# Modulated block with latent attention, depthwise convolution and a gated feed-forward

A Trainium2 kernel in Tile, and a series of changes to it. Each change is traced through the code, then its result is given.

The kernel runs one block on 512 tokens of width 1024, channels on the 128 partitions. Weights and activations are split into a high and a low fp32r part, and `mm3` forms a product with three matmuls into PSUM. A prologue builds the normalised input `hx` and interleaves the generator `fill` with the latent projections, while `nxt_w` splits prefetched weights into `ws`. The loop over eight heads computes scores, prepares the next head, attends, and spreads the depthwise taps over PE (`tap_group`) and DVE (`line`); gates, projections and the feed-forward follow. Dependencies come from tile accesses, and a tile takes its slot at its first write: long-lived results share the 58 slots of tag `act`, tag `x` has four PSUM buffers, and `wh` and `wl` have six each.

## The inputs

The reference program's inputs, by name, type and shape:

~~~text
x: float32 [1, 512, 1024]
c: float32 [1, 1024]
ctx: float32 [1, 256, 1024]
c_ctx: float32 [1024]
w_mod: float32 [1, 1024, 6144]
b_mod: float32 [1, 6144]
g_mix: float32 [1, 1024]
g_ffn: float32 [1, 1024]
w_in: float32 [1, 1024, 4800]
g_q: float32 [1, 384]
g_kv: float32 [1, 256]
w_uq: float32 [1, 384, 1536]
w_ukv: float32 [1, 256, 2048]
w_o_mla: float32 [1, 1024, 1024]
w_dw: float32 [1, 31, 1024]
b_dw: float32 [1, 1024]
ln_g: float32 [1, 1024]
ln_b: float32 [1, 1024]
w_pw: float32 [1, 1024, 1024]
w_out: float32 [1, 1024, 1024]
w_13: float32 [1, 1024, 5632]
w_2: float32 [1, 2816, 1024]
g_final: float32 [1024]
~~~

## The kernel

This version passes the check below. Parts that the changes do not touch are left out, as marked.

~~~python
import itertools
from contextlib import ExitStack, contextmanager
import numpy as np
import concourse.bass as bass
import concourse.tile as tile
from concourse import mybir
from concourse._compat import with_exitstack
F32 = mybir.dt.float32
F32R = mybir.dt.float32r
AF = mybir.ActivationFunctionType
ALU = mybir.AluOpType
AX = mybir.AxisListType
ET = mybir.EngineType
PSUM = bass.MemoryType.PSUM
P = 128
D = 1024
KD = D // P
S = 512
C = 256
H = 8
TAPS = 31
PAD = TAPS // 2
FF = 2816
KF = FF // P
EPS = 1e-6
WB = 512
NB0 = 2
NB1 = 7
W_BUFS = 6
MODS = (3, 3, 3)
MCOLS = (2, 4, 7)
UPAD = 544
UW = 520
HW = 258
WARM = (34,)
EARLY = 3
DV = (0, 2, 5)
STAPS, PTAPS, KTAPS = 1, 2, 1
GATES = {6: (0,), 7: (1, 2)}
SCALE = (128 + 64) ** -0.5
VEC = {}
_off = 0
for _n, _w in (("cs", 16), ("b_mod", 48), ("g_mix", 8), ("g_ffn", 8), ("g_q", 3), ("g_kv", 2),
               ("b_dw", 8), ("ln_g", 8), ("ln_b", 8), ("g_final", 8)):
    VEC[_n] = (_off, _off + _w)
    _off += _w
NVEC = _off
@with_exitstack
def block_kernel(ctx: ExitStack, tc: tile.TileContext, I, out):
    nc = tc.nc
    pe, act, dve, pool, sp = nc.tensor, nc.scalar, nc.vector, nc.gpsimd, nc.sync
    cp = ctx.enter_context(tc.tile_pool(name="cp", bufs=1))
    wp = ctx.enter_context(tc.tile_pool(name="wp", bufs=3))
    ap = ctx.enter_context(tc.tile_pool(name="ap", bufs=58))
    tp = ctx.enter_context(tc.tile_pool(name="tp", bufs=3))
    sm = ctx.enter_context(tc.tile_pool(name="sm", bufs=4))
    bp = ctx.enter_context(tc.tile_pool(name="bp", bufs=4))
    pp = ctx.enter_context(tc.tile_pool(name="pp", bufs=1, space=PSUM))
    dp = ctx.enter_context(tc.tile_pool(name="dp", bufs=1, space=bass.MemoryType.DRAM))
    spill = [dp.tile([P, S], F32, name=f"spill{i}") for i in range(EARLY)]
    gate_ws = [None] * EARLY
    count = [0]
    def nm(s):
        count[0] += 1
        return f"{s}{count[0]}"
    @contextmanager
    def later(offset):
        tc.cur_priority += offset
        yield
        tc.cur_priority -= offset
    def slot(dt=F32, n=512):
        return ap.tile([P, n], dt, tag="act", name=nm("a"))
    def temp(n=512, dt=F32):
        return tp.tile([P, n], dt, tag="tmp", name=nm("t"))
    def small(n, tag="sm"):
        return sm.tile([P, n], F32, tag=f"{tag}{n}", name=nm("s"))
    def pair():
        return (bp.tile([P, 512], F32R, tag="ph", name=nm("ph"), bufs=3),
                bp.tile([P, 512], F32R, tag="pl", name=nm("pl"), bufs=3))
    def split_scaled(src, hi, lo):
        act.activation(hi, src, AF.Copy, scale=SCALE)
        dve.scalar_tensor_tensor(out=lo, in0=src, scalar=SCALE, in1=hi.bitcast(F32), op0=ALU.mult, op1=ALU.subtract)
    def split(src, hi, lo):
        act.copy(hi, src)
        dve.tensor_tensor(out=lo, in0=src, in1=hi.bitcast(F32), op=ALU.subtract)
    def load_w(src, n=1024):
        raw = wp.tile([P, n], F32, tag="wr", name=nm("wr"))
        sp.dma_start(out=raw, in_=src)
        return raw
    def w_slots(n):
        return tuple([wp.tile([P, WB], F32R, tag=t, name=nm(t), bufs=W_BUFS)[:, 0:min(WB, n - a)] for a in range(0, n, WB)]
                     for t in ("wh", "wl"))
    def wc(tiles, o, n=P):
        return tiles[o // WB][:, o % WB:o % WB + n]
    def w_hi(w, raw):
        for i, h in enumerate(w[0]):
            act.copy(h, raw[:, i * WB:i * WB + h.shape[-1]])
    def w_lo(w, raw, eng=None):
        for i, (h, l) in enumerate(zip(*w)):
            (eng or dve).tensor_tensor(out=l, in0=raw[:, i * WB:i * WB + h.shape[-1]], in1=h.bitcast(F32), op=ALU.subtract)
    def split_w(raw, n=1024, eng=None):
        w = w_slots(n)
        w_hi(w, raw)
        w_lo(w, raw, eng)
        return w
    def wtile(src, n=1024):
        return split_w(load_w(src, n), n)
    def mm3(ps, wh, wl, ah, al, first, last):
        pe.matmul(ps, lhsT=wh, rhs=ah, start=first, stop=False)
        pe.matmul(ps, lhsT=wh, rhs=al, start=False, stop=False)
        pe.matmul(ps, lhsT=wl, rhs=ah, start=False, stop=last)
    def gemm(ps, w, acts, sl=slice(None)):
        wh, wl = w
        n = len(acts)
        for k, (ah, al) in enumerate(acts):
            mm3(ps, wc(wh, k * P), wc(wl, k * P), ah[:, sl], al[:, sl], k == 0, k == n - 1)
    vec = cp.tile([P, NVEC], F32, name="vec")
    wd = cp.tile([P, len(DV), 32], F32, name="wd")
    sp.dma_start(out=vec, in_=I["vec"])
    sp.dma_start(out=wd, in_=I["w_dwc"])
    cst = cp.tile([P, 1152], F32, name="cst")
    ident, cos_t, sin_t = cst[:, 0:128], cst[:, 128:640], cst[:, 640:1152]
    stackr = cp.tile([P, 512], F32R, name="stackr")
    def v(name, i=None, n=1):
        a, b = VEC[name]
        return vec[:, a:b] if i is None else vec[:, a + i:a + i + n]
    ones = cp.tile([P, P], F32, name="ones")
    dve.memset(ones, 1.0)
    mhalf = cp.tile([P, 4], F32, name="mhalf")
    dve.memset(mhalf, -0.5)
    sc = cp.tile([P, 16], F32, name="sc")
    act.activation(sc, vec[:, 0:16], AF.Silu)
    bm1 = cp.tile([P, 16], F32, name="bm1")
    dve.tensor_scalar(out=bm1[:, 0:8], in0=v("b_mod", 8, 8), scalar1=1.0, scalar2=None, op0=ALU.add)
    dve.tensor_scalar(out=bm1[:, 8:16], in0=v("b_mod", 32, 8), scalar1=1.0, scalar2=None, op0=ALU.add)
    modc = cp.tile([P, 32], F32, name="modc")
    def rstd_cols(ps, n, nb):
        var = small(nb, "var")
        dve.tensor_scalar(out=var, in0=ps, scalar1=1.0 / n, scalar2=EPS, op0=ALU.mult, op1=ALU.add)
        r = small(nb, "rst")
        pool.tensor_tensor(out=r, in0=var, in1=mhalf[:, 0:nb], op=ALU.pow)
        return r
    def spread(r, nb, psp):
        dg = temp(nb * P)
        dve.tensor_tensor(
            out=dg.rearrange("p (b j) -> p b j", b=nb),
            in0=ident.unsqueeze(1).to_broadcast([P, nb, P]),
            in1=r.unsqueeze(2).to_broadcast([P, nb, P]), op=ALU.mult)
        bc = psp(nb * P)
        pe.matmul(bc, lhsT=ones, rhs=dg, start=True, stop=True)
        return bc
    def colsum(ps, sq, nb, first, last):
        for b in range(nb):
            pe.matmul(ps[:, b:b + 1], lhsT=sq[:, b * P:(b + 1) * P], rhs=ones[:, 0:1],
                      start=first and b == 0, stop=last and b == nb - 1)
    def ps_x(n=512):
        return pp.tile([P, 512], F32, tag="x", name=nm("px"), bufs=4)[:, 0:n]
    def ps_s():
        return pp.tile([P, 1024], F32, tag="s", name=nm("ps"), bufs=2)
    hx = [(slot(F32R), slot(F32R)) for _ in range(KD)]
    def wide():
        return bp.tile([P, 768], F32, tag="p", name=nm("p"))
    def mod_steps(c, after, acc):
        acc += [slot(), slot()]
        for kc in range(8):
            for e in range(2):
                md = wide()[:, 0:512]
                dve.tensor_copy(out=md[:, 0:1], in_=after[:, 0:1])
                sp.dma_start(out=md, in_=I["w_mod25"][c, kc, :, e * 512:e * 512 + 512])
                if kc:
                    dve.scalar_tensor_tensor(out=acc[e], in0=md, scalar=sc[:, 2 * kc:2 * kc + 1], in1=acc[e], op0=ALU.mult, op1=ALU.add)
                else:
                    dve.tensor_scalar(out=acc[e], in0=md, scalar1=sc[:, 2 * kc:2 * kc + 1], scalar2=None, op0=ALU.mult)
                yield
    def mod_chunk(c, after):
        acc = []
        pump(mod_steps(c, after, acc), 99)
        return acc
    def mod_cols(c, acc):
        ps = ps_x(8)
        for i in range(8):
            pe.matmul(ps[:, i:i + 1], lhsT=acc[i // 4][:, (i % 4) * P:(i % 4 + 1) * P], rhs=ones[:, 0:1], start=True, stop=True)
        col = modc[:, c * 8:c * 8 + 8]
        dve.tensor_tensor(out=col, in0=ps, in1=bm1[:, 8:16] if c == 2 else v("b_mod", 16 + c * 8, 8), op=ALU.add)
        if c == 0:
            dve.tensor_scalar(out=col, in0=col, scalar1=0.5, scalar2=None, op0=ALU.mult)
        elif c == 2:
            dve.tensor_tensor(out=col, in0=col, in1=v("g_ffn", 0, 8), op=ALU.mult)
    xs, mods, wq, hcs = [], [], [], []
    def md_tile():
        return bp.tile([P, 2 * UW], F32, tag="ur", name=nm("md"), bufs=4)[:, 0:D]
    def pads(tag):
        return bp.tile([P, 2, UPAD], F32R, tag=tag, name=nm(tag), bufs=1)
    def row_tile(j):
        t = pads(("u", "y")[j]).bitcast(F32).rearrange("p a b -> p (a b)")[:, 0:D]
        sp.dma_start(out=t, in_=I["crow"][:, j * D:j * D + D])
        return t
    def load_md(k):
        t = md_tile()
        sp.dma_start(out=t, in_=I["w_mod1"][k])
        return t
    def load_mod(k):
        t = [slot() for _ in range(2)]
        for j in range(2):
            sp.dma_start(out=t[j], in_=I["w_mod0"][k, :, 512 * j:512 * j + 512])
        mods.append((t, load_md(k)))
        t = wide()[:, 0:384]
        sp.dma_start(out=t, in_=I["w_kv"][k])
        wq.append(t)
# ... lines 210 to 212 left out
    def row_dot(md, row, col):
        dve.scalar_tensor_tensor(out=md, in0=md, scalar=1.0, in1=row, op0=ALU.mult, op1=ALU.mult, accum_out=col)
    mod_s = cp.tile([P, 32], F32, name="mod_s")
    def shift_dots(k):
        ps = tiny(2)
        for kc in range(8):
            pe.matmul(ps, lhsT=mods[k][0][kc // 4][:, (kc % 4) * P:(kc % 4 + 1) * P], rhs=sc[:, 2 * kc:2 * kc + 2],
                      start=kc == 0, stop=kc == 7)
        act.copy(mod_s[:, 2 * k:2 * k + 2], ps)
    def scale_dot(k):
        row_dot(mods[k][1], crow, mod_s[:, 16 + k:17 + k])
    def warm(n):
        ps = tiny(P)
        for _ in range(n):
            pe.matmul(ps, lhsT=ones, rhs=ones, start=True, stop=True)
    def shift_scale(k):
        ss = small(2, "ss")
        act.activation(ss[:, 0:1], mod_s[:, 2 * k:2 * k + 1], AF.Identity, bias=v("b_mod", k))
        dve.tensor_scalar(out=ss[:, 1:2], in0=mod_s[:, 16 + k:17 + k], scalar1=bm1[:, k:k + 1], scalar2=v("g_mix", k),
                          op0=ALU.add, op1=ALU.mult)
        return ss
    def pump(it, n):
        for _ in range(n):
            if next(it, it) is it:
                break
    kva, qa, kvac, cw = [], [], [], []
    conv, o_t = [None] * KD, [None] * H
    def mm_steps(ps, w, acts):
        wh, wl = w
        n = len(acts)
        for k, (ah, al) in enumerate(acts):
            a_, b_ = wc(wh, k * P), wc(wl, k * P)
            for i, (l, r) in enumerate(((a_, ah), (a_, al), (b_, ah))):
                pe.matmul(ps, lhsT=l, rhs=r, start=k == 0 and i == 0, stop=k == n - 1 and i == 2)
                yield
    def conv_steps(i, wg=None, wa=None):
        u = None if i in DV else pads("u")
        yield u
        ps = ps_x()
        yield from mm_steps(ps, wg() if wg else wtile(I["w_in"][3 + KD + i]), hx)
        sg = temp()
        act.activation(sg, ps, AF.Tanh, scale=0.5)
        ps = ps_x()
        yield from mm_steps(ps, wa() if wa else wtile(I["w_in"][3 + i]), hx)
        if i in DV:
            if not ys:
                ys.append(pads("y").bitcast(F32))
            u = ys[0][:, DV.index(i) % 2]
            if DV.index(i) < 2:
                pool.memset(u[:, 0:PAD], 0.0)
                pool.memset(u[:, PAD + S:], 0.0)
            dve.scalar_tensor_tensor(out=sg, in0=sg, scalar=1.0, in1=ps, op0=ALU.add, op1=ALU.mult)
            act.activation(u[:, PAD:PAD + S], sg, AF.Copy, scale=0.5)
            line.append(dve_taps(i, u))
            return
        pool.memset(u[:, :, 0:PAD].bitcast(F32), 0.0)
        pool.memset(u[:, :, PAD + S:].bitcast(F32), 0.0)
        dve.scalar_tensor_tensor(out=sg, in0=sg, scalar=1.0, in1=ps, op0=ALU.add, op1=ALU.mult)
        split(sg, u[:, 0, PAD:PAD + S], u[:, 1, PAD:PAD + S])
    ys, line = [], []
    def dve_taps(i, u):
        n = DV.index(i)
        a = slot()
        conv[i] = a
        for t in range(TAPS):
            w = wd[:, n, t:t + 1]
            if t == 0:
                dve.tensor_scalar(out=a, in0=u[:, 0:S], scalar1=w, scalar2=v("b_dw", i), op0=ALU.mult, op1=ALU.add)
            else:
                dve.scalar_tensor_tensor(out=a, in0=u[:, t:t + S], scalar=w, in1=a, op0=ALU.mult, op1=ALU.add)
            yield
    def taps(n):
        for _ in range(n):
            while line and next(line[0], line) is line:
                line.pop(0)
    def tap_rows(u, g):
        ur = bp.tile([P, 2, UW], F32R, tag="ur", name=nm("ur"), bufs=4)
        for s_ in range(4):
            pool.dma_start(out=ur[32 * s_:32 * s_ + 32].bitcast(F32), in_=u[32 * g:32 * g + 32, :, 8 * s_:8 * s_ + UW].bitcast(F32))
        return ur
    def tap_group(w, ur, g, parts):
        ps = ps_s()
        for q in range(2):
            dst = ps[:, q * 512:q * 512 + HW]
            for m in range(2):
                o = (2 * g + m) * P
                x = 4 * m + HW * q
                mm3(dst, wc(w[0], o), wc(w[1], o), ur[:, 0, x:x + HW], ur[:, 1, x:x + HW], m == 0, m == 1)
        e = bp.tile([P, 2 * HW], F32, tag="e", name=nm("e"), bufs=2)
        act.activation(e.rearrange("p (q n) -> p q n", q=2), ps.rearrange("p (q n) -> p q n", q=2)[:, :, 0:HW], AF.Copy, scale=0.5)
        for j in range(4):
            pool.dma_start(out=parts[j][32 * g:32 * g + 32, :], in_=e[32 * j:32 * j + 32, j:j + S])
    def tap_sum(i, parts):
        a = parts[0]
        conv[i] = a
        dve.scalar_tensor_tensor(out=a, in0=parts[1], scalar=v("b_dw", i), in1=a, op0=ALU.add, op1=ALU.add)
        for t in parts[2:]:
            dve.tensor_tensor(out=a, in0=a, in1=t, op=ALU.add)
    def evac(ps, n=512):
        h, l = slot(F32R), slot(F32R)
        split(ps, h, l)
        return h, l
    vt = {}
    def prep_v(wh, wl, g):
        tiles = []
        for j in range(3):
            ps = ps_x()
            for b in range(2):
                tb = 2 * j + b
                for k in range(2):
                    ah, al = kva[k] if tb < 4 else kvac[k]
                    o = (tb if tb < 4 else tb - 4) * P
                    dst = ps[:, b * 256:(b + 1) * 256]
                    rh, rl = wc(wh, k * 256, 256), wc(wl, k * 256, 256)
                    pe.matmul(dst, lhsT=ah[:, o:o + P], rhs=rh, start=k == 0, stop=False)
                    pe.matmul(dst, lhsT=ah[:, o:o + P], rhs=rl, start=False, stop=False)
                    pe.matmul(dst, lhsT=al[:, o:o + P], rhs=rh, start=False, stop=k == 1)
            tiles.append(evac(ps))
        vt[g] = tiles
    kt = {}
    def prep_kx(wh, wl, base):
        ps = ps_x()
        for k in range(2):
            o = base + k * P
            mm3(ps, wc(wh, o), wc(wl, o), kva[k][0], kva[k][1], k == 0, k == 1)
        return evac(ps)
    def prep_kc(wh, wl, base, h, kx):
        ps = ps_x(C)
        for k in range(2):
            o = base + k * P
            mm3(ps, wc(wh, o), wc(wl, o), kvac[k][0], kvac[k][1], k == 0, k == 1)
        kc = slot(F32R)
        split(ps, kc[:, 0:C], kc[:, C:2 * C])
        kt[h] = (kx, (kc[:, 0:C], kc[:, C:2 * C]))
    qn, qs = {}, {}
    def prep_qn(wh, wl, h):
        ps = ps_x()
        for k in range(3):
            mm3(ps, wc(wh, k * P), wc(wl, k * P), qa[k][0], qa[k][1], k == 0, k == 2)
        qn[h] = slot(F32R), slot(F32R)
        split_scaled(ps, *qn[h])
    def prep_qr(wh, wl):
        ps = ps_x()
        for k in range(3):
            o = 384 + k * P
            mm3(ps, wc(wh, o), wc(wl, o), qa[k][0], qa[k][1], k == 0, k == 2)
        return rope_split(rope_ts(ps))
    def rope_ts(ps):
        ts = []
        for tab in (cos_t, sin_t):
            t = temp()
            dve.tensor_tensor(out=t, in0=ps, in1=tab, op=ALU.mult)
            ts.append(t)
        return ts
    def rope_split(ts):
        o = []
        for t in ts:
            o.append(pair())
            split(t, *o[-1])
        return o
    def rope_sum(ps, terms, e):
        for i, hl in enumerate(terms):
            o = (2 * e + i) * P
            for j, x in enumerate(hl):
                pe.matmul(ps, lhsT=stackr[:, o:o + P], rhs=x, start=i + j == 0, stop=i + j == 2)
    def stack_q(h, terms):
        ps = ps_x()
        rope_sum(ps, terms, h % 2)
        t = slot(F32R)
        act.activation(t, ps, AF.Copy, scale=SCALE)
        dve.scalar_tensor_tensor(out=t[64:128, :], in0=ps[64:128, :], scalar=SCALE, in1=t[64:128, :].bitcast(F32),
                                 op0=ALU.mult, op1=ALU.subtract)
        qs[h] = t
    def prep(h):
        o = h % 2 * D
        n = 640 if o else D
        w = wtile(I["w_uq"][h // 2, :, o:o + n], n)
        if o:
            prep_qn(*w, h)
            kx = prep_kx(*w, n - 256)
            prep_kc(*w, n - 256, h, kx)
            return
        terms = prep_qr(*w)
        prep_qn(*w, h)
        kx = prep_kx(*w, n - 256)
        prep_kc(*w, n - 256, h, kx)
        stack_q(h, terms)
        prep_v(*wtile(I["w_uv"][h // 2], 512), h // 2)
        stack_q(h + 1, terms)
    def scores(h, qb):
# ... lines 403 to 405 left out
        q0 = qb * P
        for i, (l, rx_, rc_) in enumerate((
                (qh, kxh, kch), (qh, kxl, kcl), (ql, kxh, kch),
                (qs[h], krh, krc[:, 0:C]), (qs[h], krl, krc[:, C:2 * C]))):
            pe.matmul(s[:, 0:512], lhsT=l[:, q0:q0 + P], rhs=rx_, start=i == 0, stop=i == 4)
            pe.matmul(s[:, 512:768], lhsT=l[:, q0:q0 + P], rhs=rc_, start=i == 0, stop=i == 4)
        nmx = small(1, "nmx")
        dve.reduce_max(nmx, s[:, 0:768], axis=AX.X, negate=True)
        p = wide()
        den = small(1, "den")
# ... lines 416 to 420 left out
    def attend(h, ps_, i, urs):
        g, e = h // 2, h % 2
        po = ps_x()
        if urs:
            w = wtile(I["w_dwx"][i])
            parts = [slot() for _ in range(4)]
        for kb in range(6):
            pt = ps_x()
            for qb in range(4):
                pe.transpose(pt[:, qb * P:(qb + 1) * P], ps_[qb][:, kb * P:(kb + 1) * P], ident)
            ph, pl = pair()
            split(pt, ph, pl)
            vh, vl = vt[g][kb // 2]
            o = (kb % 2) * 256 + e * P
            mm3(po, vh[:, o:o + P], vl[:, o:o + P], ph, pl, kb == 0, kb == 5)
            if urs and 1 <= kb <= 4:
                tap_group(w, urs[kb - 1], kb - 1, parts)
            taps(KTAPS)
        a = slot()
        act.copy(a, po)
        o_t[h] = a
        return (i, parts) if urs else None
    def gate_steps(i):
        ps = ps_x()
        yield from mm_steps(ps, gate_ws[i], hx)
        t = slot()
        act.activation(t, ps, AF.Tanh, scale=0.5)
        pool.dma_start(out=spill[i], in_=t)
    def gate_w(i, after=None):
        raw = wp.tile([P, D], F32, tag="wr", name=nm("wr"))
        if after is not None:
            act.copy(raw[:, 0:1], after[:, 0:1])
        sp.dma_start(out=raw, in_=I["w_in"][i])
        return split_w(raw)
    def gate(i, after=None, w=None):
        w = w or gate_w(i, after)
        ps = ps_x()
        gemm(ps, w, hx)
        t = slot()
        act.activation(t, ps, AF.Tanh, scale=0.5)
        return t
    sg_mla = [None] * KD
    def gate_mla(i, after=None, w=None):
        sg_mla[i] = gate(19 + KD + i, after, w)
    with tc.manual_schedule(engines={ET.PE, ET.DVE, ET.Activation, ET.Pool, ET.SP}):
# ... lines 466 to 474 left out
        for k in range(KD):
            sq = ssq if k == 0 else temp()
            act.activation(sq, xs[k], AF.Square)
            if k:
# ... lines 479 to 481 left out
        st = tiny(4)
        colsum(st, ssq, 4, True, True)
        r = rstd_cols(st, D, 4)
        shift_dots(0)
# ... lines 486 to 491 left out
        for k in range(KD):
# ... lines 493 to 495 left out
            if k == 4:
                WS = [(I["w_qa"][j], D) for j in range(3)] + [(I["w_in"][3 + o], D) for o in (KD, 0, KD + 1, 1)]
                WS += [(I["w_in"][19 + KD - EARLY + i], D) for i in range(EARLY)] + [(I["w_in"][1], D), (I["w_in"][2], D)]
                WS += [(I["w_uq"][0, :, 0:D], D), (I["w_in"][0], D), (I["w_uv"][0], 512)]
                raws, ws, loaded = [load_w(*w_) for w_ in WS[:3]], [], [3]
                sp.dma_start(out=cst[:, 128:1152], in_=I["cst"][:, 128:1152])
                ccrow = row_tile(1)
# ... lines 503 to 509 left out
            t = temp()
            dve.scalar_tensor_tensor(out=t, in0=xs[k], scalar=ss[:, 1:2], in1=rx if k else bc, op0=ALU.mult, op1=ALU.mult)
            act.activation(hh, t, AF.Identity, bias=ss[:, 0:1])
            if k == 0:
# ... lines 514 to 519 left out
            for j in range(3):
                pe.matmul(accx[j], lhsT=wc(w[0], j * P), rhs=hh, start=k == 0, stop=False)
            if nxt:
                w2 = w_slots(384)
# ... lines 524 to 526 left out
            for j in range(3):
                pe.matmul(accx[j], lhsT=wc(w[1], j * P), rhs=hh, start=False, stop=False)
            for j in range(3):
                pe.matmul(accx[j], lhsT=wc(w[0], j * P), rhs=hl, start=False, stop=k == KD - 1)
            if nxt:
                w = w2
            if k == KD - 2:
                mds = [load_md(j) for j in range(4)]
            if k == KD - 1:
                ws.append(split_w(raws.pop(0)))
                raws.append(load_w(*WS[3]))
                loaded[0] = 4
        def squares(srcs, n):
            o = []
            for p_ in srcs:
                sq = slot(n=n)
                act.activation(sq, p_, AF.Square)
                o.append(sq)
            return o
        def added(o):
            for sq in o[1:]:
                dve.tensor_tensor(out=o[0], in0=o[0], in1=sq, op=ALU.add)
            return o[0]
        def diag(r, n):
            dg = slot(n=n)
            dve.tensor_tensor(
                out=dg.rearrange("p (b j) -> p b j", b=n // P),
                in0=ident.unsqueeze(1).to_broadcast([P, n // P, P]),
                in1=r.unsqueeze(2).to_broadcast([P, n // P, P]), op=ALU.mult)
            return dg
        def bcast(dg, n):
            bc = tiny(n)
            pe.matmul(bc, lhsT=ones, rhs=dg, start=True, stop=True)
            o = slot(n=n)
            act.copy(o, bc)
            return o
        def latent_t(srcs, g, bc, dst, n):
            ts = []
            for i, s_ in enumerate(srcs):
                t = slot(n=n)
                dve.scalar_tensor_tensor(out=t, in0=s_, scalar=v(g, i), in1=bc, op0=ALU.mult, op1=ALU.mult)
                act.copy(dst[i][0], t)
                ts.append(t)
            return ts
        def latent_lo(ts, dst):
            for i, t in enumerate(ts):
                dve.tensor_tensor(out=dst[i][1], in0=t, in1=dst[i][0].bitcast(F32), op=ALU.subtract)
        for n_, lst in ((2, kva), (3, qa)):
# ... lines 575 to 581 left out
        def fill():
            for j in range(3):
                yield from mm_steps(accq[j], ws[j], hx)
            for i in range(2):
                it = conv_steps(i, lambda: ws[3 + 2 * i], lambda: ws[4 + 2 * i])
                us.append(next(it))
                yield from it
            for i in range(EARLY):
                gate_ws[i] = ws[7 + i]
                yield from gate_steps(i)
        def nxt_w(n=1):
            for _ in range(n):
                ws.append(split_w(raws.pop(0), WS[len(ws)][1]))
                if loaded[0] < len(WS):
                    raws.append(load_w(*WS[loaded[0]]))
                    loaded[0] += 1
        def dot():
            k = len(done)
            done.append(k)
            row_dot(mds[k], ccrow, mod_s[:, 24 + k:25 + k])
            if k + 4 < KD:
                mds.append(load_md(k + 4))
        done, us = [], []
        F = fill()
# ... lines 606 to 609 left out
        kq = added(squares(accx[0:2], S))
        pump(F, 9)
        colsum(st_kv, kq, 4, True, True)
        r_kv = rstd_cols(st_kv, 256, 4)
        tk = rope_ts(accx[2])
        nxt_w()
        tk = rope_split(tk)
        dg_kv = diag(r_kv, S)
        pump(F, 14)
        bc_kv = bcast(dg_kv, S)
        act.copy(stackr, mats)
        pump(F, 9)
        qq = squares(accq[0:1], S)
        rope_sum(accx[2], tk, 0)
        tkv = latent_t(accx[0:2], "g_kv", bc_kv, kva, S)
        act.copy(krh, accx[2])
        nxt_w()
        latent_lo(tkv, kva)
        dve.tensor_tensor(out=krl, in0=accx[2], in1=krh.bitcast(F32), op=ALU.subtract)
        pump(F, 18)
        qq += squares(accq[1:2], S)
        dve.tensor_tensor(out=qq[0], in0=qq[0], in1=qq[1], op=ALU.add)
        act.activation(ccrow, ccrow, AF.Silu)
        cq = squares(ctxs, C)
        nxt_w()
        dot()
        pump(F, 23)
        qq += squares(accq[2:3], S)
        q2 = slot()
        act.copy(q2, accq[2])
        dve.tensor_tensor(out=qq[0], in0=qq[0], in1=qq[2], op=ALU.add)
        nxt_w()
        dot()
        pump(F, 6)
        for i, sq in enumerate(cq):
            colsum(st_c, sq, 2, i == 0, i == KD - 1)
        r_c = rstd_cols(st_c, D, 2)
        dg_c = diag(r_c, C)
        pump(F, 4)
        colsum(st_q, qq[0], 4, True, True)
        r_q = rstd_cols(st_q, 384, 4)
        dot()
        dg_q = diag(r_q, S)
        pump(F, 14)
        bc_q = bcast(dg_q, S)
        tq = latent_t([accq[0], accq[1], q2], "g_q", bc_q, qa, S)
        nxt_w()
        latent_lo(tq, qa)
        dot()
        pump(F, 10)
        rc = bcast(dg_c, C)
        dot()
        nxt_w()
        dot()
        dot()
        dot()
        pump(F, 14)
        ssc = cp.tile([P, 16], F32, name="ssc")
        dve.tensor_tensor(out=ssc[:, 0:8], in0=mod_s[:, 0:16].rearrange("p (k e) -> p k e", e=2)[:, :, 1], in1=v("b_mod", 0, 8), op=ALU.add)
        dve.tensor_tensor(out=ssc[:, 8:16], in0=mod_s[:, 24:32], in1=bm1[:, 0:8], op=ALU.add)
        dve.tensor_tensor(out=ssc[:, 8:16], in0=ssc[:, 8:16], in1=v("g_mix", 0, 8), op=ALU.mult)
        nxt_w()
        pump(F, 24)
        ts = []
        for k in range(KD + 1):
            if k < KD:
                t = temp(C)
                dve.scalar_tensor_tensor(out=t, in0=ctxs[k], scalar=ssc[:, 8 + k:9 + k], in1=rc, op0=ALU.mult, op1=ALU.mult)
                hc = slot(F32R)
                hcs.append((hc[:, 0:C], hc[:, C:2 * C]))
                act.activation(hcs[k][0], t, AF.Identity, bias=ssc[:, k:k + 1])
                ts.append(t)
            if k:
                dve.scalar_tensor_tensor(out=hcs[k - 1][1], in0=ts[k - 1], scalar=ssc[:, k - 1:k], in1=hcs[k - 1][0].bitcast(F32),
                                         op0=ALU.add, op1=ALU.subtract)
            if k in (2, 5):
                nxt_w()
            if k:
                pump(F, 6)
        nxt_w()
        pump(F, 12)
        nxt_w()
        pump(F, 12)
        pkv = ps_x()
        gemm(pkv[:, 0:C], ws[10], hcs)
        pump(F, 12)
        gemm(pkv[:, C:2 * C], ws[11], hcs)
        kq = squares([pkv[:, 0:C], pkv[:, C:2 * C]], C)
        nxt_w()
        wu = ws[12]
        kq = added(kq)
        pump(F, 99)
        colsum(st_c2, kq, 2, True, True)
        r_c2 = rstd_cols(st_c2, 256, 2)
        terms = prep_qr(*wu)
        dg_c = diag(r_c2, C)
        nxt_w()
        prep_qn(*wu, 0)
        bc_c = bcast(dg_c, C)
        pkr = ps_x(C)
        gemm(pkr, ws[13], hcs)
        latent_lo(latent_t([pkv[:, 0:C], pkv[:, C:2 * C]], "g_kv", bc_c, kvac, C), kvac)
        nxt_w()
        split(pkr, krc[:, 0:C], krc[:, C:2 * C])
        stack_q(0, terms)
        kx = prep_kx(*wu, 768)
        stack_q(1, terms)
        prep_kc(*wu, 768, 0, kx)
        prep_v(*ws[14], 0)
    parts, wait = None, None
    cur = (1, us[1])
    for h in range(H):
        i, u = cur or (None, None)
        urs = [tap_rows(u, g) for g in range(4)] if cur else None
        pr = []
        it = conv_steps(h + 2) if h < 6 else iter(())
        u = next(it, None)
        cur = (h + 2, u) if h < 6 and h + 2 not in DV else None
        for qb in range(4):
            pr.append(scores(h, qb))
            taps(STAPS)
            if qb == 1:
                pump(it, 24)
        pump(it, 99)
        if parts:
            tap_sum(*parts)
        if h + 1 < H:
            prep(h + 1)
            taps(PTAPS)
        for j in GATES.get(h, ()):
            gate_mla(j, o_t[max(h - 2, 0)] if h > 1 else None)
        parts = attend(h, pr, i, urs)
    if parts:
        tap_sum(*parts)
    taps(99)
    for i in range(sum(len(g) for g in GATES.values()), KD):
        gate_mla(i, o_t[6])
    if True:
        maccs = [[], [], []]
        mods_it = itertools.chain(*(mod_steps(i, o_t[7], maccs[i]) for i in range(3)))
        tot = slot()
        for i in range(1, KD):
            dve.tensor_tensor(out=tot, in0=conv[0] if i == 1 else tot, in1=conv[i], op=ALU.add)
        sg_conv = [gate(19 + i, o_t[6]) for i in range(2)]
        mean = ps_x()
        pe.matmul(mean, lhsT=ones, rhs=tot, start=True, stop=True)
        ssq = slot()
        for i in range(KD):
            dve.scalar_tensor_tensor(out=conv[i], in0=mean, scalar=-1.0 / D, in1=conv[i], op0=ALU.mult, op1=ALU.add)
            sq = temp() if i else ssq
            act.activation(sq, conv[i], AF.Square)
            if i:
                dve.tensor_tensor(out=ssq, in0=ssq, in1=sq, op=ALU.add)
        for i in range(2, 7 - EARLY):
            sg_conv.append(gate(19 + i, o_t[6]))
            pump(mods_it, MODS[0])
        st = ps_x(4)
        colsum(st, ssq, 4, True, True)
        sg_conv.append(gate(19 + 7 - EARLY, o_t[6]))
        for i in range(EARLY):
            t = slot()
            act.copy(t[:, 0:1], o_t[6][:, 0:1])
            sp.dma_start(out=t, in_=spill[i])
            sg_conv.append(t)
        oa = []
        for h in range(H):
            a, b = slot(F32R), slot(F32R)
            split(o_t[h], a, b)
            oa.append((a, b))
        bc = spread(rstd_cols(st, D, 4), 4, ps_x)
        yc = []
        for i in range(KD):
            dve.tensor_tensor(out=conv[i], in0=conv[i], in1=bc, op=ALU.mult)
            t = temp()
            act.activation(t, conv[i], AF.Silu, bias=v("ln_b", i), scale=v("ln_g", i))
            a, b = slot(F32R), slot(F32R)
            split(t, a, b)
            yc.append((a, b))
        m1 = []
        for i in range(KD):
            w = wtile(I["w_o"][i])
            ps = ps_x()
            gemm(ps, w, oa)
            dve.scalar_tensor_tensor(out=sg_mla[i], in0=sg_mla[i], scalar=1.0, in1=ps, op0=ALU.add, op1=ALU.mult)
            m1.append(sg_mla[i])
            pump(mods_it, MODS[1])
        mg = []
        for i in range(KD):
            w = wtile(I["w_pw"][i])
            ps = ps_x()
            gemm(ps, w, yc)
            t = sg_conv[i]
            dve.scalar_tensor_tensor(out=t, in0=t, scalar=1.0, in1=ps, op0=ALU.add, op1=ALU.mult)
# ... lines 803 to 805 left out
            mg.append((a, b))
            pump(mods_it, MODS[2])
            if i in MCOLS:
                mod_cols(MCOLS.index(i), maccs[MCOLS.index(i)])
        HALF = (slice(0, 256), slice(256, 512))
        x2 = []
        sq2 = slot()
        ssqs = [sq2[:, 0:256], sq2[:, 256:512]]
        def out_tile(i, ps, sl, hf):
            dve.scalar_tensor_tensor(out=x2[i][:, sl], in0=ps, scalar=modc[:, i:i + 1], in1=x2[i][:, sl], op0=ALU.mult, op1=ALU.add)
            for q in hf:
                sq = temp(256)
                act.activation(sq, x2[i][:, HALF[q]], AF.Square)
                if i == 0:
                    dve.tensor_copy(out=ssqs[q], in_=sq)
                else:
                    dve.tensor_tensor(out=ssqs[q], in0=ssqs[q], in1=sq, op=ALU.add)
        for i in range(KD):
            t = slot() if i < 5 else bp.tile([P, 2 * UW], F32, tag="ur", name=nm("x2"), bufs=4)[:, 0:S]
# ... lines 825 to 827 left out
        for i in range(5):
            ps = ps_x()
            gemm(ps, wtile(I["w_out"][i]), mg)
            out_tile(i, ps, slice(0, 512), (0, 1))
        wo = {i: wtile(I["w_out"][i]) for i in (5, 6, 7)}
        hx2 = [(slot(F32R), slot(F32R)) for _ in range(KD)]
        gt = []
        def glu(pa, pb):
            a = temp()
            act.activation(a, pa, AF.Silu)
            t = temp()
            dve.tensor_tensor(out=t, in0=pb, in1=a, op=ALU.mult)
            h, l = pair() if len(gt) >= KF - 3 else (slot(F32R), slot(F32R))
            split(t, h, l)
            gt.append((h, l))
        def half(i, q, hooks={}):
            ps = ps_x(256)
            wh, wl = wo[i]
            for k in range(KD):
                if k in hooks:
                    hooks[k]()
                mm3(ps, wc(wh, k * P), wc(wl, k * P), mg[k][0][:, HALF[q]], mg[k][1][:, HALF[q]], k == 0, k == KD - 1)
            return ps
        def half_out(i, q, ps):
            sl = HALF[q]
            dve.scalar_tensor_tensor(out=x2[i][:, sl], in0=ps, scalar=modc[:, i:i + 1], in1=x2[i][:, sl], op0=ALU.mult, op1=ALU.add)
            sq = temp(256)
            act.activation(sq, x2[i][:, sl], AF.Square)
            if i < 7:
                dve.tensor_tensor(out=ssqs[q], in0=ssqs[q], in1=sq, op=ALU.add)
            return sq
        st, bcs, dgs, sq7 = [None, None], [None, None], [None, None], [None, None]
        def n_part(q):
            st[q] = ps_x(2)
            colsum(st[q], ssqs[q], 2, True, False)
        def n_sum(q):
            colsum(st[q], sq7[q], 2, False, True)
        def n_diag(q, r):
            dgs[q] = temp(256)
            dve.tensor_tensor(
                out=dgs[q].rearrange("p (b j) -> p b j", b=2),
                in0=ident.unsqueeze(1).to_broadcast([P, 2, P]),
                in1=r.unsqueeze(2).to_broadcast([P, 2, P]), op=ALU.mult)
        def n_bcast(q):
            bcs[q] = ps_x(256)
            pe.matmul(bcs[q], lhsT=ones, rhs=dgs[q], start=True, stop=True)
        pend = []
        def n_lo():
            if pend:
                q, k, t = pend.pop()
                hh, hl = hx2[k]
                dve.scalar_tensor_tensor(out=hl[:, HALF[q]], in0=t, scalar=modc[:, 8 + k:9 + k], in1=hh[:, HALF[q]].bitcast(F32),
                                         op0=ALU.add, op1=ALU.subtract)
        def n_hx(q, *ks):
            sl = HALF[q]
            for k in ks:
                t = temp(256)
                dve.scalar_tensor_tensor(out=t, in0=x2[k][:, sl], scalar=modc[:, 16 + k:17 + k], in1=bcs[q], op0=ALU.mult, op1=ALU.mult)
                act.activation(hx2[k][0][:, sl], t, AF.Identity, bias=modc[:, 8 + k:9 + k])
                n_lo()
                pend.append((q, k, t))
        def mm_half(ps, w, k, q):
            mm3(ps[:, HALF[q]], wc(w[0], k * P), wc(w[1], k * P), hx2[k][0][:, HALF[q]], hx2[k][1][:, HALF[q]], k == 0, k == KD - 1)
# ... lines 891 to 936 left out
        glu(pa[:, 0:512], pa[:, 512:1024])
        gemm(pb[:, 512:1024], wtile(I["w_13"][KF + 1]), hx2)
        glu(pb[:, 0:512], pb[:, 512:1024])
        for j in range(2, KF):
            ps = ps_s()
            pab = [ps[:, 0:512], ps[:, 512:1024]]
            for e, o in enumerate((j, KF + j)):
                w = wtile(I["w_13"][o])
                gemm(pab[e], w, hx2)
# ... lines 946 to 952 left out
        PARTS = ((0, 8), (8, 16), (16, 22))
# ... lines 954 to 962 left out
        def w_2(i):
            return [wtile(I["w_2"][i, :, a * P:b * P], (b - a) * P) for a, b in PARTS]
        def w2_gemm(ps, ws, sl, hooks={}):
            for (a, b), (wh, wl) in zip(PARTS, ws):
                for k in range(a, b):
                    if k in hooks:
                        hooks[k]()
                    o = (k - a) * P
                    mm3(ps, wc(wh, o), wc(wl, o), gt[k][0][:, sl], gt[k][1][:, sl], k == 0, k == KF - 1)
# ... lines 972 to 978 left out
        def f_part(q):
            st[q] = ps_x(2)
            colsum(st[q], ssqs[q], 2, True, False)
        def f_sum(q, sq):
            colsum(st[q], sq, 2, False, True)
            r = rstd_cols(st[q], D, 2)
            dg[q] = temp(256)
            dve.tensor_tensor(
                out=dg[q].rearrange("p (b j) -> p b j", b=2),
                in0=ident.unsqueeze(1).to_broadcast([P, 2, P]),
                in1=r.unsqueeze(2).to_broadcast([P, 2, P]), op=ALU.mult)
# ... lines 990 to 1002 left out
        def f_tile(ps, q):
            sl = HALF[q]
            dve.scalar_tensor_tensor(out=x2[i][:, sl], in0=ps, scalar=modc[:, 24 + i:25 + i], in1=x2[i][:, sl], op0=ALU.mult, op1=ALU.add)
            sq = temp(256)
            act.activation(sq, x2[i][:, sl], AF.Square)
            act.activation(xg[i][:, sl], x2[i][:, sl], AF.Copy, scale=v("g_final", i))
            return sq
# ... lines 1010 to 1036 left out
def _cols(a):
    a = np.asarray(a).reshape(-1, P)
    return a.T
def _tiles(w):
    k, n = w.shape
    return np.ascontiguousarray(w.reshape(k // P, P, n // P, P).transpose(2, 1, 0, 3)).reshape(n // P, P, k)
# ... lines 1043 to 1078 left out
def _tap_blocks(w):
    pad = np.zeros((32, D), np.float32)
    pad[:TAPS] = w
    pad = pad.reshape(4, 2, 4, KD, 4, 32)
    o = np.zeros((KD, 4, 32, 4, 2, 4, 32), np.float32)
    for c in range(32):
        o[:, :, c, :, :, :, c] = pad[..., c].transpose(3, 0, 4, 1, 2)
    return o.reshape(KD, P, D)
SHAPES = {
# ... lines 1088 to 1092 left out
def program():
    import concourse.bacc as bacc
    nc = bacc.Bacc("TRN2", target_bir_lowering=False, num_devices=1, dynamic_dma_scratch_size=2048)
    ins = {n: nc.dram_tensor(f"in_{n}_dram", s, F32, kind="ExternalInput").ap() for n, s in SHAPES.items()}
    out = nc.dram_tensor("out_0_dram", (KD, P, S), F32, kind="ExternalOutput").ap()
    with tile.TileContext(nc) as tc:
        block_kernel(tc, ins, out)
    return nc
def kernel(**inputs):
    from concourse.bass_utils import run_bass_kernel_spmd
    arrays = {f"in_{n}_dram": a for n, a in _layout(inputs).items()}
    r = run_bass_kernel_spmd(program(), [arrays], core_ids=[0])
    got = r.results[0]["out_0_dram"]
    return np.ascontiguousarray(got.reshape(D, S).T).reshape(1, S, D)
~~~

## The check

Each version is built for the chip and then run in the instruction-level simulator with its race detector on. The run must end, and the outputs must be finite and agree with the reference within bounds. A version can fail by a data race (a PSUM bank conflict among them), a semaphore race, a deadlock, NaN or inf, wrong values, a read of memory that it has not written, or a refusal by the build. The simulator fills memory that was never written with NaN and refuses most reads of bytes that still belong to an earlier tile. Tile gives a tile its slot at its first write; tiles of one tag take their slots in the order in which the code first writes them, while other ready work may be reordered; a deadlock over slots is found when the kernel is built.

## Change 1, to the kernel above

~~~diff
--- before.py
+++ after.py
@@ -33,7 +33,7 @@
 UW = 520
 HW = 258
 WARM = (34,)
-EARLY = 3
+EARLY = 5
 DV = (0, 2, 5)
 STAPS, PTAPS, KTAPS = 1, 2, 1
 GATES = {6: (0,), 7: (1, 2)}
@@ -687,7 +687,11 @@
             if k:
                 pump(F, 6)
         nxt_w()
-        pump(F, 12)
+        pump(F, 24)
+        nxt_w()
+        pump(F, 22)
+        nxt_w()
+        pump(F, 4)
         nxt_w()
         pump(F, 12)
         pkv = ps_x()
@@ -715,8 +719,18 @@
         kx = prep_kx(*wu, 768)
         stack_q(1, terms)
         prep_kc(*wu, 768, 0, kx)
-        prep_v(*ws[14], 0)
-    parts, wait = None, None
+        prep_v(*ws[16], 0)
+    tot, summed, tots = [], [], []
+    def add_tot():
+        for i in summed + [i for n, i in enumerate(DV) if n < len(DV) - len(line)]:
+            if i not in tots:
+                tots.append(i)
+                if len(tots) == 2:
+                    tot.append(slot())
+                    dve.tensor_tensor(out=tot[0], in0=conv[tots[0]], in1=conv[i], op=ALU.add)
+                elif len(tots) > 2:
+                    dve.tensor_tensor(out=tot[0], in0=tot[0], in1=conv[i], op=ALU.add)
+    parts = None
     cur = (1, us[1])
     for h in range(H):
         i, u = cur or (None, None)
@@ -733,6 +747,9 @@
         pump(it, 99)
         if parts:
             tap_sum(*parts)
+            summed.append(parts[0])
+        if h > 6:
+            add_tot()
         if h + 1 < H:
             prep(h + 1)
             taps(PTAPS)
@@ -741,18 +758,17 @@
         parts = attend(h, pr, i, urs)
     if parts:
         tap_sum(*parts)
+        summed.append(parts[0])
     taps(99)
+    add_tot()
     for i in range(sum(len(g) for g in GATES.values()), KD):
         gate_mla(i, o_t[6])
     if True:
         maccs = [[], [], []]
         mods_it = itertools.chain(*(mod_steps(i, o_t[7], maccs[i]) for i in range(3)))
-        tot = slot()
-        for i in range(1, KD):
-            dve.tensor_tensor(out=tot, in0=conv[0] if i == 1 else tot, in1=conv[i], op=ALU.add)
         sg_conv = [gate(19 + i, o_t[6]) for i in range(2)]
         mean = ps_x()
-        pe.matmul(mean, lhsT=ones, rhs=tot, start=True, stop=True)
+        pe.matmul(mean, lhsT=ones, rhs=tot[0], start=True, stop=True)
         ssq = slot()
         for i in range(KD):
             dve.scalar_tensor_tensor(out=conv[i], in0=mean, scalar=-1.0 / D, in1=conv[i], op0=ALU.mult, op1=ALU.add)
~~~

The change raises `EARLY` to 5, adds `nxt_w` and `pump` calls, reads `ws[16]` in `prep_v`, and sums the `conv` tiles through `add_tot` from head 7. Two things are to be checked: whether every index into `ws` names the `WS` entry its reader needs, and whether `add_tot` reads each `conv[i]` exactly once and after its last tap.

`nxt_w` appends in the order of `WS`, so `ws[n]` holds `WS[n]`. With `EARLY = 5` the list has three `w_qa` entries, four for the convolution, five gates at 7 to 11, `w_in[1]` and `w_in[2]` at 12 and 13, `w_uq` at 14, `w_in[0]` at 15 and `w_uv` at 16. Of the readers after the gates, only `prep_v(*ws[16], 0)` follows it. `gemm(pkv[:, 0:C], ws[10], hcs)` and its partner on `ws[11]` multiply the context by gate weights `w_in[25]` and `w_in[26]`. `wu = ws[12]` hands `w_in[1]` to `prep_qr`, `prep_qn`, `prep_kx` and `prep_kc`, and `pkr` is formed from `w_in[2]`.

All these tiles are written and 1024 columns wide, so no read is unwritten or out of range. `kvac`, which feeds every head's context keys and values, `krc`, and head 0's queries and keys come out finite and wrong.

At head 7 `add_tot` takes 1, 3, 4, 6, 7 from `summed`, and 0 and 2, because `line` still holds `dve_taps(5)`. The call after `taps(99)` adds 5. Each tile enters `tot` once and complete; the output is wrong through the weights.

Verdict: it gives wrong values.

Result: the version gave wrong values.

~~~text
output 0 (1, 512, 1024): relative error 3.300e-01 (under 2e-2 is asked for); farthest at (0, 25, 279): 97.63448333740234 for -56.07765197753906
~~~

## Change 2, to the kernel above

~~~diff
--- before.py
+++ after.py
@@ -33,7 +33,7 @@
 UW = 520
 HW = 258
 WARM = (34,)
-EARLY = 3
+EARLY = 5
 DV = (0, 2, 5)
 STAPS, PTAPS, KTAPS = 1, 2, 1
 GATES = {6: (0,), 7: (1, 2)}
@@ -687,16 +687,20 @@
             if k:
                 pump(F, 6)
         nxt_w()
-        pump(F, 12)
+        pump(F, 24)
+        nxt_w()
+        pump(F, 22)
+        nxt_w()
+        pump(F, 4)
         nxt_w()
         pump(F, 12)
         pkv = ps_x()
-        gemm(pkv[:, 0:C], ws[10], hcs)
+        gemm(pkv[:, 0:C], ws[12], hcs)
         pump(F, 12)
-        gemm(pkv[:, C:2 * C], ws[11], hcs)
+        gemm(pkv[:, C:2 * C], ws[13], hcs)
         kq = squares([pkv[:, 0:C], pkv[:, C:2 * C]], C)
         nxt_w()
-        wu = ws[12]
+        wu = ws[14]
         kq = added(kq)
         pump(F, 99)
         colsum(st_c2, kq, 2, True, True)
@@ -707,7 +711,7 @@
         prep_qn(*wu, 0)
         bc_c = bcast(dg_c, C)
         pkr = ps_x(C)
-        gemm(pkr, ws[13], hcs)
+        gemm(pkr, ws[15], hcs)
         latent_lo(latent_t([pkv[:, 0:C], pkv[:, C:2 * C]], "g_kv", bc_c, kvac, C), kvac)
         nxt_w()
         split(pkr, krc[:, 0:C], krc[:, C:2 * C])
@@ -715,8 +719,18 @@
         kx = prep_kx(*wu, 768)
         stack_q(1, terms)
         prep_kc(*wu, 768, 0, kx)
-        prep_v(*ws[14], 0)
-    parts, wait = None, None
+        prep_v(*ws[16], 0)
+    tot, summed, tots = slot(), [], []
+    def add_tot():
+        done_ = summed + [i for n, i in enumerate(DV) if n < len(DV) - len(line)]
+        for i in done_ if h < 7 or parts is None else range(KD):
+            if i not in tots:
+                tots.append(i)
+                if len(tots) == 2:
+                    dve.tensor_tensor(out=tot, in0=conv[tots[0]], in1=conv[i], op=ALU.add)
+                elif len(tots) > 2:
+                    dve.tensor_tensor(out=tot, in0=tot, in1=conv[i], op=ALU.add)
+    parts = None
     cur = (1, us[1])
     for h in range(H):
         i, u = cur or (None, None)
@@ -733,6 +747,9 @@
         pump(it, 99)
         if parts:
             tap_sum(*parts)
+            summed.append(parts[0])
+        if h > 3:
+            add_tot()
         if h + 1 < H:
             prep(h + 1)
             taps(PTAPS)
@@ -741,15 +758,14 @@
         parts = attend(h, pr, i, urs)
     if parts:
         tap_sum(*parts)
+        summed.append(parts[0])
     taps(99)
+    add_tot()
     for i in range(sum(len(g) for g in GATES.values()), KD):
         gate_mla(i, o_t[6])
     if True:
         maccs = [[], [], []]
         mods_it = itertools.chain(*(mod_steps(i, o_t[7], maccs[i]) for i in range(3)))
-        tot = slot()
-        for i in range(1, KD):
-            dve.tensor_tensor(out=tot, in0=conv[0] if i == 1 else tot, in1=conv[i], op=ALU.add)
         sg_conv = [gate(19 + i, o_t[6]) for i in range(2)]
         mean = ps_x()
         pe.matmul(mean, lhsT=ones, rhs=tot, start=True, stop=True)
~~~

The change raises `EARLY` to 5, shifts the later `ws` indices by two, and sums the `conv` tiles into `tot` through `add_tot` from head 4. Two things are to be checked: whether every `conv[i]` holds all its taps when `add_tot` reads it, and whether the 58 `act` slots cover `tot` from its first write at head 4.

Heads 0 to 6 issue 12 taps each, and head 7 four before its `add_tot`: 88. `line` runs 0, 2, 5 at 31 each, so `conv[5]` then has 26. Heads 4 to 6 add finished tiles only, but at head 7 `parts` is set, `range(KD)` is taken, and `conv[5]` enters five taps short. The build stops before that fault, in head 5.

At head 4 `tots` gets 1, 3, 4 and 0, so `tot` is written and held until `mean`. In head 5, `prep(6)` enters `prep_v` with `hx` 16, `kva` 4, `qa` 6, `kvac` 2, `krh`, `krl`, `krc` 3, `conv` 6, `o_t` 5, `vt[2]` 6, head 6's `qn`, `kx`, `kc`, `qs` 6, and `tot`: 55. `evac` of `j = 0` and `h` of `j = 1` make 58; `l` waits.

The first pair of `vt[2]` goes after `attend(5)` has used two `pt` tiles. The four `x` buffers hold `ps` of `j = 1`, of `j = 2` and of `stack_q(7)`, all awaiting `act` slots from `l` on, and `po`. The second `pt` gets none. `prep(7)`, which would free `qa`, needs `x`; `scores(6)` needs the `p` tiles those transposes read. Nothing moves.

Verdict: it deadlocks.

Result: the version deadlocked.

~~~text
DeadlockException: Deadlock detected!
Tile a857_3719 (needed by I-3721, InstTensorTensor from kernel.py::85) is waiting for a slot of tag 'act' of pool 'ap' (bufs=58); all of that tag's slots are held by a10_108, a11_109, a12_110, a133_562, a134_563, a135_564, a136_565, a137_566, a138_567, a139_568, a13_111, a140_569, a141_570, a142_571, a143_572, a144_573, a145_574, a146_575, a147_576, a14_112, a15_113, a16_114, a1_99, a2_100, a343_1468, a353_1508, a3_101, a401_1704, a431_1862, a4_102, a521_2246, a579_2484, a591_2532, a5_103, a610_2643, a674_2916, a675_2917, a677_2933, a678_2934, a680_2950, a681_2951, a690_2975, a6_104, a720_3133 [cut]
Tile px876_3777 (needed by I-3778, InstMatmult from kernel.py::430) is waiting for a slot of tag 'x' of pool 'pp' (bufs=4); all of that tag's slots are held by px855_3705, px858_3722, px861_3739, px863_3749.
[cut]
~~~

## Change 3, to the kernel above

~~~diff
--- before.py
+++ after.py
@@ -33,7 +33,7 @@
 UW = 520
 HW = 258
 WARM = (34,)
-EARLY = 3
+EARLY = 5
 DV = (0, 2, 5)
 STAPS, PTAPS, KTAPS = 1, 2, 1
 GATES = {6: (0,), 7: (1, 2)}
@@ -687,16 +687,20 @@
             if k:
                 pump(F, 6)
         nxt_w()
-        pump(F, 12)
+        pump(F, 24)
+        nxt_w()
+        pump(F, 22)
+        nxt_w()
+        pump(F, 4)
         nxt_w()
         pump(F, 12)
         pkv = ps_x()
-        gemm(pkv[:, 0:C], ws[10], hcs)
+        gemm(pkv[:, 0:C], ws[12], hcs)
         pump(F, 12)
-        gemm(pkv[:, C:2 * C], ws[11], hcs)
+        gemm(pkv[:, C:2 * C], ws[13], hcs)
         kq = squares([pkv[:, 0:C], pkv[:, C:2 * C]], C)
         nxt_w()
-        wu = ws[12]
+        wu = ws[14]
         kq = added(kq)
         pump(F, 99)
         colsum(st_c2, kq, 2, True, True)
@@ -707,7 +711,7 @@
         prep_qn(*wu, 0)
         bc_c = bcast(dg_c, C)
         pkr = ps_x(C)
-        gemm(pkr, ws[13], hcs)
+        gemm(pkr, ws[15], hcs)
         latent_lo(latent_t([pkv[:, 0:C], pkv[:, C:2 * C]], "g_kv", bc_c, kvac, C), kvac)
         nxt_w()
         split(pkr, krc[:, 0:C], krc[:, C:2 * C])
@@ -715,8 +719,18 @@
         kx = prep_kx(*wu, 768)
         stack_q(1, terms)
         prep_kc(*wu, 768, 0, kx)
-        prep_v(*ws[14], 0)
-    parts, wait = None, None
+        prep_v(*ws[16], 0)
+    tot, summed, tots = [], [], []
+    def add_tot():
+        for i in summed + [i for n, i in enumerate(DV) if n < len(DV) - len(line)]:
+            if i not in tots:
+                tots.append(i)
+                if len(tots) == 2:
+                    tot.append(slot())
+                    dve.tensor_tensor(out=tot[0], in0=conv[tots[0]], in1=conv[i], op=ALU.add)
+                elif len(tots) > 2:
+                    dve.tensor_tensor(out=tot[0], in0=tot[0], in1=conv[i], op=ALU.add)
+    parts = None
     cur = (1, us[1])
     for h in range(H):
         i, u = cur or (None, None)
@@ -733,6 +747,9 @@
         pump(it, 99)
         if parts:
             tap_sum(*parts)
+            summed.append(parts[0])
+        if h > 6:
+            add_tot()
         if h + 1 < H:
             prep(h + 1)
             taps(PTAPS)
@@ -741,18 +758,17 @@
         parts = attend(h, pr, i, urs)
     if parts:
         tap_sum(*parts)
+        summed.append(parts[0])
     taps(99)
+    add_tot()
     for i in range(sum(len(g) for g in GATES.values()), KD):
         gate_mla(i, o_t[6])
     if True:
         maccs = [[], [], []]
         mods_it = itertools.chain(*(mod_steps(i, o_t[7], maccs[i]) for i in range(3)))
-        tot = slot()
-        for i in range(1, KD):
-            dve.tensor_tensor(out=tot, in0=conv[0] if i == 1 else tot, in1=conv[i], op=ALU.add)
         sg_conv = [gate(19 + i, o_t[6]) for i in range(2)]
         mean = ps_x()
-        pe.matmul(mean, lhsT=ones, rhs=tot, start=True, stop=True)
+        pe.matmul(mean, lhsT=ones, rhs=tot[0], start=True, stop=True)
         ssq = slot()
         for i in range(KD):
             dve.scalar_tensor_tensor(out=conv[i], in0=mean, scalar=-1.0 / D, in1=conv[i], op0=ALU.mult, op1=ALU.add)
~~~

The change raises `EARLY` to 5, shifts the later `ws` indices by two with extra `nxt_w` and `pump` calls, and sums the `conv` tiles through `add_tot` from head 7. Two things are to be checked: whether each `nxt_w` finds `wh` and `wl` slots that earlier pumped matmuls release, and whether `add_tot` adds every `conv[i]` once, after its last tap.

`w_slots(1024)` takes two `wh` and two `wl` tiles, and `W_BUFS = 6`, so up to `ws[12]`, while the entries are released in order, `ws[n]` reuses the slots of `ws[n - 3]`. `fill` issues 24 matmuls per entry; entries 7 to 11 end at 192, 216, 240, 264 and 288. The pumps stand at 193 when `ws[10]` is split, 217 for `ws[11]`, 239 for `ws[12]`, 243 for `ws[13]`. `ws[12]` waits for 240, and `ws[13]` for slots that 252 and the first `pkv` gemm, on `ws[12]`, release; the following pumps and that `gemm` issue these before the `gemm` that reads the new entry; the pumped matmuls need `hx`, weights already split, and `ps` tiles that take their `x` buffers ahead of `pkv`. `ws[14]` is split after 267, behind the last reads of `ws[10]` and `ws[12]`, and `pump(F, 99)` issues 288 before `prep_qr(*wu)`. `ws[15]` and `ws[16]` follow the `pkv` gemms. Every split gets its slots, and indices 12 to 16 match `WS`.

At head 7 `add_tot` takes 1, 3, 4, 6, 7 from `summed`, and 0 and 2, since `line` holds only `dve_taps(5)`, at tap 26 of 31. The six taps of `attend(7)` finish it, and the second call adds 5.

`range(2, 7 - EARLY)` is now empty, yet the later loops pump 24 + 24 modulation steps: `mod_cols` needs 16, 32, 48 and has 33, 39, 48.

Verdict: it passes the check.

Result: the version passed the check.
